# A change to a kernel

A Trainium2 kernel in Tile. Each change is traced through the code before it is run; then its result is given, and at the end why.

## The inputs

From the reference program:

~~~python
D_MODEL = 1024
BATCH = 1
SEQ = 512
DEPTH = 2
DEC_BATCH = 8
DEC_SEQ = 1
PAST_LEN = 2048
PAGE_SIZE = 128
N_A_LAYERS = DEPTH // 2
N_B_LAYERS = DEPTH - N_A_LAYERS
POOL_WINDOWS = (2, 4, 8, 16)
N_POOL_GROUPS = len(POOL_WINDOWS)
POOL_GROUP = D_MODEL // N_POOL_GROUPS
POOL_BUF = max(POOL_WINDOWS) - 1
N_HEADS = 16
N_KV = 4
HPG = N_HEADS // N_KV
HEAD_DIM = D_MODEL // N_HEADS
ROT_DIM = HEAD_DIM // 4
ROPE_THETA = 500000.0
L_CMP = 32
STRIDE = 16
CMP_PARTS = L_CMP // STRIDE
CMP_HIDDEN = 2 * HEAD_DIM
L_SEL = 64
SEL_RATIO = L_SEL // STRIDE
N_SEL = 16
WINDOW = 512
N_BRANCH = 3
D_FF = 4 * D_MODEL
NSA_QBLOCK = 32
RMS_EPS = 1e-6
NEG_INF = -1e30
FORCE_SCORE = 1e9
kernel_name = 'yoco_pool_nsa_step'
_drawn_inputs = setup_inputs
def setup_inputs(seed: int = 0) -> dict:
    key = jax.random.key(seed)
    ks = jax.random.split(key, 24)
    f32 = jnp.float32
    n_pages = PAST_LEN // PAGE_SIZE
    n_used = DEC_BATCH * n_pages
    n_pool = n_used + max(1, n_used // 4)
    win_buf = min(WINDOW, PAST_LEN)
    def nrm(k, shape, s=1.0):
        return jax.random.normal(k, shape, f32) * s
    page_table = jax.random.permutation(ks[6], n_pool)[:n_used].reshape(DEC_BATCH, n_pages).astype(jnp.int32)
    return {
        'x_prompt': nrm(ks[0], (BATCH, SEQ, D_MODEL)),
        'x_sample': nrm(ks[1], (DEC_BATCH, DEC_SEQ, D_MODEL)),
        'state_pool': nrm(ks[2], (N_A_LAYERS, DEC_BATCH, POOL_BUF, D_MODEL)),
        'cache_cmp_kv': nrm(ks[3], (n_pool, PAGE_SIZE, 2, N_KV, HEAD_DIM)),
        'cache_sel_kv': nrm(ks[4], (n_pool, PAGE_SIZE, 2, N_KV, HEAD_DIM)),
        'state_win_kv': nrm(ks[5], (DEC_BATCH, win_buf, 2, N_KV, HEAD_DIM)),
        'page_table': page_table,
        'norm_mix': 1.0 + nrm(ks[7], (DEPTH, D_MODEL), 0.05),
        'norm_ffn': 1.0 + nrm(ks[8], (DEPTH, D_MODEL), 0.05),
        'pool_w': nrm(ks[9], (N_A_LAYERS, N_POOL_GROUPS, POOL_GROUP, POOL_GROUP), POOL_GROUP ** -0.5),
        'pool_scale': 1.0 + nrm(ks[10], (N_A_LAYERS, D_MODEL), 0.1),
        'w_qg': nrm(ks[11], (N_B_LAYERS, D_MODEL, N_HEADS * HEAD_DIM + N_HEADS * N_BRANCH), D_MODEL ** -0.5),
        'w_o': nrm(ks[12], (N_B_LAYERS, N_HEADS * HEAD_DIM, D_MODEL), (N_HEADS * HEAD_DIM) ** -0.5),
        'norm_kv': 1.0 + nrm(ks[13], (D_MODEL,), 0.05),
        'w_kv': nrm(ks[14], (D_MODEL, N_BRANCH * 2 * N_KV * HEAD_DIM), D_MODEL ** -0.5),
        'cmp_pe': nrm(ks[15], (L_CMP, 2, HEAD_DIM), 0.1),
        'cmp_w1': nrm(ks[16], (2, L_CMP, HEAD_DIM, CMP_HIDDEN), (L_CMP * HEAD_DIM) ** -0.5),
        'cmp_w2': nrm(ks[17], (2, CMP_HIDDEN, HEAD_DIM), CMP_HIDDEN ** -0.5),
        'mlp_up': nrm(ks[18], (DEPTH, D_MODEL, D_FF), D_MODEL ** -0.5),
        'mlp_down': nrm(ks[19], (DEPTH, D_FF, D_MODEL), D_FF ** -0.5),
        'norm_final': 1.0 + nrm(ks[20], (D_MODEL,), 0.05),
    }
def setup_inputs(seed=0):
    import zlib
    import numpy as np
    out = dict(_drawn_inputs(seed))
    spreads = {}
    factors = {'cache_sel_kv': 3.282, 'cmp_pe': 3.359}
    for name, (base, spread) in spreads.items():
        noise = np.random.default_rng([zlib.crc32(name.encode()), seed]).standard_normal(out[name].shape)
        drawn = base * np.exp(spread * noise) if base else spread * noise
        out[name] = __import__('jax').numpy.asarray(drawn.astype(out[name].dtype))
    for name, factor in factors.items():
        out[name] = (out[name] * factor).astype(out[name].dtype)
    return out
~~~

## The kernel

This version passes the check below. Parts that the changes do not touch are left out, as marked.

~~~python
import concourse.bass as bass
import concourse.tile as tile
from concourse import mybir
from concourse.bass import ds
F32 = mybir.dt.float32
F32R = mybir.dt.float32r
BF16 = mybir.dt.bfloat16
I32 = mybir.dt.int32
AF = mybir.ActivationFunctionType
OP = mybir.AluOpType
AX = mybir.AxisListType
PSUM = bass.MemoryType.PSUM
P = 128
T = 512
DB = 8
NT = T + DB
NH = NT // 2
CT = 8
NPAGE = 16
NPOOL = 160
# ... lines 21 to 28 stand in the diff
KV_ORDER = (0, 1, 3, 2, 4, 5, 6, 7, 8, 9, 10, 13, 11, 12, 14, 15, 17, 19, 16, 20, 18)
KV_LATER = ((0, 0, 1), (0, 0, 0), (0, 0, 1), (0, 0, 2), (0, 2, 0), (0, 3, 2), (0, 0, 1), (1, 1, 2), (0, 0, 1), (0, 1, 2), (0, 2, 1), (1, 2, 0))
# ... lines 31 to 34 left out
class Buf:
    def __init__(self, kind):
        self.kind, self.users = kind, []
class Op:
    def __init__(self, eng, cost, run, after=(), bufs=(), due=1e9, lag=0.2, bias=0.0):
        self.bias = bias
        self.eng, self.cost, self.run, self.due, self.lag = eng, cost, run, due, lag
        self.after, self.bufs, self.end = [o for o in after if o], bufs, None
        for b in bufs:
            b.users.append(self)
def emit(ops, rings, taken=()):
# ... lines 46 to 104 left out
    after = None
    def __init__(self, pe=None, post=None, prep=None, loads=(), hook=None, free_prep=None, free_pe=None, bar=False):
        self.pe, self.post, self.prep, self.loads, self.hook, self.bar = pe, post, prep, loads, hook, bar
        self.free_prep, self.free_pe = free_prep or {}, free_pe or {}
def trunk(tc, a, o):
    nc = tc.nc
    a_in = a
    V, S, G, TE = nc.vector, nc.scalar, nc.gpsimd, nc.tensor
    pools = {}
    def pool(key, bufs=1, **kw):
        cm = tc.tile_pool(name=key, bufs=bufs, **kw)
        pools[key] = (cm, cm.__enter__())
# ... lines 117 to 122 left out
    con = pool("con")
# ... lines 124 to 127 left out
    hsave = pool("hd", space=bass.MemoryType.DRAM).tile([P, CT, NT], F32, name="hsave")
    ptab = con.tile([1, 2 * DB * NPAGE], I32, name="ptab")
    eps = con.tile([P, 1], F32, name="eps")
    bias_pe = con.tile([P, 2], F32, name="bias_pe")
    masks = con.tile([P, 384], BF16, name="masks")
    identb = con.tile([P, P], BF16, name="identb")
    pe_sb = con.tile([P, 2, 2, 8], F32, name="pe_sb")
    w2 = con.tile([P, 2, 2, 64], F32, name="w2")
    accn = con.tile([P, NT], F32, name="accn")
# ... lines 137 to 147 left out
    def lo_of(out, x, hi):
        V.tensor_tensor(out, x, hi.bitcast(F32), op=OP.subtract)
    class W:
        def __init__(self, src, kt=8, m=128, hi=None, lo=None, home=lambda: (wp, 2)):
# ... lines 152 to 170 left out
    def gemm(ps, w, xs, koff=0, m=128, cols=(0, 1)):
# ... lines 172 to 251 left out
        box = {}
        def pe():
            for i in range(2):
                box[i] = st["aux"]()
                TE.matmul(box[i][:, 0:NH], onesm, accn[:, i * NH:(i + 1) * NH], start=True, stop=True)
# ... lines 257 to 266 left out
    xn = xnp.tile([P, CT, 2, NT], F32R, name="xn")
# ... lines 268 to 284 left out
        box = {}
        def pe():
            box["ps"] = pp.tile([P, 512], F32, name="aux", bufs=2)
            for p in range(2):
                for r in range(8):
                    TE.matmul(box["ps"][:, 0:1], w1u[e, p].raw[:, r], pe_sb[:, e, p, r:r + 1],
                              start=(p == 0 and r == 0), stop=(p == 1 and r == 7))
        def post():
            V.tensor_copy(bias_pe[:, e:e + 1], box["ps"][:, 0:1])
# ... lines 294 to 320 left out
        box = cmpbox.setdefault((b, e), {})
# ... lines 322 to 341 left out
        def pe():
            if rq == 0:
                box["ps"] = pp.tile([P, 512], F32, name="hid", bufs=2)
            for r in range(2):
                for p in range(2):
                    wk = 8 * p + 2 * rq + r
                    for wt, x in ((w1hi, part["hi"]), (w1hi, part["lo"]), (w1lo, part["hi"])):
                        TE.matmul(box["ps"][:, 0:508], wt[:, wk], x[:, r, 4 * p:4 * p + 508],
                                  start=(rq == 0 and r == 0 and p == 0 and wt is w1hi and x is part["hi"]),
                                  stop=(rq == 3 and r == 1 and p == 1 and wt is w1lo))
# ... lines 352 to 376 left out
                box["ps"] = [pp.tile([P, 512], F32, name="hid", bufs=2) for _ in range(2)]
# ... lines 378 to 410 left out
        box = cmpbox[b, e]
        def pe():
            ps = pp.tile([P, 512], F32, name="aux", bufs=2)
            box["ps2"] = ps.rearrange("p (g n) -> p g n", g=4)
            for gh in range(2):
                TE.matmul(box["ps2"][64 * gh:64 * gh + 64, 0:2, 0:127], w2[:, e, 0], box["h"][:, 2 * gh:2 * gh + 2, 0:127],
                          start=True, stop=True, skip_group_check=True)
# ... lines 418 to 460 left out
        box = {}
        def pe():
            box["ps"] = [pp.tile([P, 512], F32, name="aux", bufs=2) for i in range(2)]
            for ct in range(CT):
                for i in range(2):
                    TE.matmul(box["ps"][i][:, 0:NH], onesm, first_sq[ct // 2][:, ct % 2, i * NH:(i + 1) * NH],
                              start=(ct == 0), stop=(ct == CT - 1))
# ... lines 468 to 471 left out
        box = {}
# ... lines 473 to 486 left out
            n = pu.tile([P, 2, 16 + T], F32, name="ws", bufs=2)
# ... lines 488 to 500 left out
        return st["mm"].tile([P, 2, 512], F32, name="mm", bufs=2)
    st["mm"] = pmm
    def gemm_job(w, xs, post, koff=0, m=128, load=True, kind="w"):
        box = {}
        def pe():
            box["ps"] = mm_tile()
            gemm(box["ps"], w, xs() if callable(xs) else xs, koff, m)
# ... lines 508 to 527 left out
            t = pu.tile([P, 2, 16 + T], F32, name="ws", bufs=2) if c < 2 else pu.tile([P, 2, NT], F32, name="wd", bufs=2)
# ... lines 529 to 533 left out
    steps = iter([lambda: squares((0, 1)), lambda: squares((2, 3))] + [f for gi in range(4) for f in pool_steps(gi)])
# ... lines 535 to 551 left out
    def mlp_jobs(l, filler, done, before=lambda: None):
        ap, kind = {}, "w2" if l else "w"
# ... lines 554 to 557 left out
        at = {}
# ... lines 559 to 591 left out
        js.append(Job(hook=lambda: close(*["wz"] * l, "ap")))
        return js
    def last_quarter(xs):
        ws = [W(a["down"][1, 3, ct], home=lambda: (pools["wz"][1], CT)) for ct in range(CT)]
# ... lines 596 to 599 left out
            def pe():
                box["ps"] = mm_tile()
                gemm(box["ps"], ws[ct], xs(), cols=(i,))
            def post():
                V.tensor_add(h[:, ct, sl], h[:, ct, sl], box["ps"][:, i, 0:NH])
# ... lines 605 to 618 left out
            def pe():
                box["ps"] = st["aux"]()
                TE.matmul(box["ps"][:, 0:NH], onesm, accn[:, sl], start=True, stop=False)
                TE.matmul(box["ps"][:, 0:NH], onesm, sq[i][:, sl], start=False, stop=True)
# ... lines 623 to 642 left out
    def spill():
        G.dma_start(hsave, h)
    kb = {}
    def open_b():
        close("pf", "pa")
        kv = pool("kv", side="right")
# ... lines 649 to 655 stand in the diff
        st["tmp"] = rp
        kb["rope"] = rp.tile([P, 2, NT], F32, name="rope")
        nc.sync.dma_start(kb["rope"], a["rope"])
        kt = pool("ktmp")
        kb["X2"] = [kt.tile([P, 8, 2, 33, 4], F32R, name=f"X2_{e}") for e in range(2)]
        for e in range(2):
            G.memset(kb["X2"][e][:, :, :, 32].bitcast(F32), 0.0)
# ... lines 663 to 678 left out
        box = {}
# ... lines 680 to 717 left out
        box = {}
        def pe():
            t = kb["vt", br, gl]
            box["ps"] = st["aux"]()
            for k in range(4):
                TE.transpose(box["ps"][:, 128 * k:128 * k + 128], t[:, 128 * k:128 * k + 128], ident)
            box["pn"] = st["aux"]("hid")
            TE.transpose(box["pn"][0:DB, 0:128], t[:, T:], ident)
# ... lines 726 to 732 left out
    def pcmp_jobs(e):
        box = {}
        ws = [W(a["w1"][e, p]) for p in range(2)]
        def part(p):
            def pe():
                if p == 0:
                    box["ps"] = pp.tile([P, 512], F32, name="hid", bufs=2)[:, 0:256].rearrange("p (c n g) -> p c n g", c=2, n=32)
                for r in range(8):
                    for wt in (ws[p].hi, ws[p].lo):
                        TE.matmul(box["ps"], wt[:, r], kb["X2"][e][:, r, :, p:p + 32],
                                  start=(p == 0 and r == 0 and wt is ws[p].hi), stop=(p == 1 and r == 7 and wt is ws[p].lo))
            def post():
                if p == 0:
                    return
# ... lines 747 to 754 stand in the diff
            if e == 0:
# ... lines 756 to 770 stand in the diff
    def delayed(posts, ds):
# ... lines 772 to 775 left out
    def kvu(br, e, gl):
        return gemm_job(W(a["wkv"][br, e, gl]), xpairs, kv_post(br, e, gl))
# ... lines 778 to 782 left out
    jobs.append(Job(hook=open_b))
# ... lines 784 to 787 left out
    ck0.post = [ck0.post, spill]
    side = [k[0], norm_job(rope_rn), *k[1:6], ck0, k[6], ck1, k[7], cv0, cke, vt_job(1, 0), k[8], cv1, k[9], vt_job(1, 1), cve, k[10], k[11]]
    for x, d in zip(k, KV_LATER):
        x.post = delayed(x.post, d)
# ... lines 792 to 794 left out
    def open_q():
        close("ktmp", "pp")
        qp = pool("qp", side="right")
        kb["QO"] = [con.tile([P, 4, 2, NT], F32R, name="h"), qp.tile([P, 4, 2, NT], F32R, name="QOb")]
        kb["Qpad"] = qp.tile([P, DB, 2, 32], F32, name="Qpad")
        kb["Gt"] = qp.tile([P, 5, 48], F32, name="Gt")
        kb["Gh"] = qp.tile([P, 16, 12], F32, name="Gh")
# ... lines 802 to 810 stand in the diff
        gl, j = divmod(t, 4)
        box = {}
        def evac(ps):
            q, u = box["q"], box["u"] = st["tmp"].tile([P, NT], F32, name="kt", bufs=4), tmp()
            V.stream_shuffle(halves(u), view(ps), SHUF)
            V.tensor_tensor(halves(q), view(ps), halves(kb["rope"][:, 0]), op=OP.mult)
        def turn(E):
# ... lines 818 to 834 left out
        evac, turn, high, new, low = q_steps(t)
# ... lines 836 to 840 left out
    def gate_job():
        box = {}
        def pe():
            ps = box["ps"] = st["aux"]()
            for i in range(5):
                n = 128 if i < 4 else DB
                TE.transpose(ps[0:n, 48 * i:48 * i + 48], kb["gt"][0:48, 128 * i:128 * i + n], ident[0:48, 0:48])
        def post():
            ps, Gt = box["ps"].rearrange("p (i c) -> p i c", c=32), kb["Gt"]
            for rows, cols in ((slice(0, 128), slice(0, 4)), (slice(0, DB), slice(4, 5))):
                src = box["ps"][:, 0:240].rearrange("p (i c) -> p i c", i=5)[rows, cols]
                d = Gt[rows, cols]
                S.activation(d, src, AF.Exp, scale=-1.0)
                V.tensor_scalar(d, d, 1.0, None, op0=OP.add)
# ... lines 855 to 864 stand in the diff
        g, hd, Ps = 2 * s + t // 4, hd_of(t, s), {}
        def mm(out, l, r, start=False, stop=False):
# ... lines 867 to 937 stand in the diff
            X, Y = sc[:, 0], sc[:, 1]
            mm(X, Q(3), K(0, 32, 544), start=True)
            mm(X, Q(3), K(1, 32, 544), stop=True)
# ... lines 941 to 949 stand in the diff
    qs = [gemm_job(W(a["wq"][t]), xpairs, q_post(t) if t < CT - 1 else last_q[0]) for t in range(CT)]
    jobs.append(Job(hook=open_q))
    jobs.append(gemm_job(W(a["wg"], m=48), xpairs, gate_post, m=48))
    def early(k):
        pe, maxima, weights, sums, scale = scores[0][k][1]
        return Job(pe=pe, post=[maxima, weights, lambda: (sums(), scale())])
    for x, d in zip(qs[:-1], Q_LATER):
        x.post = delayed(x.post, d)
    js = [vt_job(2, 0), qs[0], gate_job(), vt_job(2, 1), qs[1], early(2), qs[2], early(1), qs[3], early(0)] + qs[4:]
    jobs += [js[x] for x in Q_ORDER]
    def open_c():
# ... lines 961 to 963 left out
        ab["A"] = [wp.tile([P, 9, 128], F32R, name="wlo", bufs=2) for _ in range(2)]
        for x in ab["A"]:
            G.memset(x[:, 0].bitcast(F32), 0.0)
    jobs.append(Job(hook=open_c))
    run(jobs, 2)
    jobs = []
    PT = {}
    def blocks(p, kind):
        q0, q1 = 2 * p, 2 * p + 1
# ... lines 973 to 987 stand in the diff
                pt = ab["A"][0].rearrange("p b n -> p (b n)")
                ab["A"].reverse()
# ... lines 990 to 1007 stand in the diff
                pt = PT[t, s, p, kind]
                for br, kt, b0, b1 in blocks(p, kind)[1]:
                    for z in range(2):
                        if kind == "A":
                            c0, c1 = (1 + 4 * z + b0) if b0 >= 0 else 0, 1 + 4 * z + b1
# ... lines 1013 to 1021 stand in the diff
            if s == 0:
                ab["ot"] = ab["p"].tile([P, T], F32, name="ot", bufs=2)
            box["ot"] = ab["ot"]
            x = box["x"] = ab["p"].tile([P, T], F32, name="oh", bufs=1)
            S.activation(x[me], ab["pv"][other], AF.Copy)
        def add():
            V.tensor_add(box["ot"][me], ab["pv"][me], box["x"][me])
        def high():
# ... lines 1030 to 1033 left out
    sb = {}
    def open_s():
        sp = sb["p"] = pool("sp")
        sb["S"] = sp.tile([P, 2689], F32, name="S")
# ... lines 1038 to 1042 left out
        G.iota(lane, pattern=[[0, 1]], base=0, channel_multiplier=1)
# ... lines 1044 to 1046 left out
        sb["sm"] = sp.tile([P, 16], F32, name="ssm")
        sb["mx"] = sp.tile([P, 12], F32, name="smx")
        sb["den"] = sp.tile([P, 5], F32, name="sden")
        sb["bias"] = sp.tile([P, 32], F32, name="sbias")
# ... lines 1051 to 1056 left out
        return ab["ps"].tile([P, 512], F32, name="sv", bufs=1)
    def shared():
        return ab["ps"].tile([P, 512], F32, name="pt", bufs=2)
# ... lines 1060 to 1067 left out
    def sc_cmp():
        box = {}
        def pe():
            box["ps"] = own()
            qk16(box["ps"], 127, lambda b, gl: ckT[:, gl, b, 0:127])
        def maxima():
            V.tensor_reduce(sb["sm"][:, 0:1], box["ps"][:, 0:127], axis=AX.X, op=OP.max, negate=True)
        def weights():
            S.activation(sb["S"][:, 0:127], box["ps"][:, 0:127], AF.Exp, bias=sb["sm"][:, 0:1], accum_out=sb["sm"][:, 4:5])
        def scale():
            Pc = sb["S"][:, 0:127]
            V.reciprocal(sb["sm"][:, 8:9], sb["sm"][:, 4:5])
            V.tensor_scalar(Pc, Pc, sb["sm"][:, 8:9], None, op0=OP.mult)
        return pe, maxima, weights, scale
    def sc_imp():
        box = {}
        def pe():
            box["ps"] = own()
            TE.matmul(box["ps"][0:32, 0:127], sb["cs"][:, 0:32], sb["S"][:, 0:127], start=True, stop=True)
        def copy():
            imp = sb["imp"] = sb["p"].tile([32, 128], F32, name="imp")
            V.tensor_copy(imp[:, 0:127], box["ps"][0:32, 0:127])
            V.tensor_scalar(sb["S"][:, 0:127], sb["S"][:, 0:127], sb["gs"][:, 2:3], None, op0=OP.mult)
        def sums():
            imp, sp = sb["imp"], sb["p"]
            def at(x):
                return imp[:, 4 + x:4 + x + 4 * 29 + 1:4]
            sc = sb["sc"] = sp.tile([32, 30], F32, name="bsc")
            offs = [m - n for m in range(4) for n in range(2)]
            V.tensor_tensor(sc, at(offs[0]), at(offs[1]), op=OP.add)
            for x in offs[2:]:
                V.tensor_tensor(sc, sc, at(x), op=OP.add)
        def pair(out, op):
            si = sb["sc"][:, :, None].to_broadcast([32, 30, 30])
            sj = sb["sc"][:, None, :].to_broadcast([32, 30, 30])
            V.tensor_tensor(out, sj, si, op=op)
# ... lines 1104 to 1120 left out
        box = {}
        def pe():
            box["ps"] = own()
            TE.matmul(box["ps"][:, 0:32], sb["cs"][0:32, 32:160], sb["mk"], start=True, stop=True)
        def post():
            V.tensor_scalar(sb["bias"], box["ps"][:, 0:32], -1.0, 1e30, op0=OP.add, op1=OP.mult)
# ... lines 1127 to 1150 left out
    def two(window, z, q, c):
        w = window.rearrange("b c p n -> c p b n") if len(window.shape) == 4 else window.rearrange("b c p i n -> c p b (i n)")
        return w[c - 8, :, z + 4 * q:z + 4 * q + 3:2]
# ... lines 1154 to 1159 left out
        def pe(z):
            if z == 0:
                box["ps"] = own()
            for gl in range(2):
                for q in range(4):
                    b = 2 * q + z
                    TE.matmul(box["ps"][32 * q:32 * q + 32, 0:256], kb["Qpad"][:, b, gl],
                              box[b].rearrange("p i (l n) -> p l i n", l=2)[:, gl],
                              start=(z == 0 and gl == 0), stop=(z == 1 and gl == 1), skip_group_check=True,
                              tile_position=(0, 32 * q))
# ... lines 1170 to 1172 left out
                V.tensor_tensor(dst.rearrange("p (k n) -> p k n", k=4), box["ps"][:, 0:256].rearrange("p (k n) -> p k n", k=4),
                                sb["bias"][:, 4 * c:4 * c + 4, None].to_broadcast([P, 4, 64]), op=OP.add)
            else:
                V.tensor_copy(dst, box["ps"][:, 0:256])
        def maximum():
            x = c if c < 8 else c + 1
            V.tensor_reduce(sb["mx"][:, x:x + 1], sb["S"][:, key_cols(c)], axis=AX.X, op=OP.max)
        return pe, post, maximum
    def sc_new():
        box = {}
        def pe():
            box["ps"] = own()
            for br in range(2):
                qk16(box["ps"][:, br:br + 1], 1, lambda b, gl: kb["KN"][:, br, gl, b:b + 1])
        def post():
            for br, (x, y) in enumerate(((2175, 8), (2688, 11))):
                V.tensor_copy(sb["S"][:, x:x + 1], box["ps"][:, br:br + 1])
                V.tensor_copy(sb["mx"][:, y:y + 1], box["ps"][:, br:br + 1])
# ... lines 1191 to 1194 left out
            V.tensor_reduce(sb["sm"][:, c:c + 1], sb["mx"][:, 0:9] if c == 1 else sb["mx"][:, 9:12], axis=AX.X, op=OP.max, negate=True)
        def weights(i):
            x = sb["S"][:, slice(*PIECES[c][i])]
            S.activation(x, x, AF.Exp, bias=sb["sm"][:, c:c + 1], accum_out=sb["den"][:, 4 * c - 4 + i:4 * c - 3 + i])
# ... lines 1199 to 1201 left out
                V.tensor_reduce(sb["sm"][:, 5:6], sb["den"][:, 0:4], axis=AX.X, op=OP.add)
# ... lines 1203 to 1206 left out
        def scale(i):
            x = sb["S"][:, slice(*PIECES[c][i])]
            V.tensor_scalar(x, x, sb["sm"][:, 8 + c:9 + c], None, op0=OP.mult)
            if i == len(PIECES[c]) - 1:
                V.tensor_scalar(sb["PN"][:, c - 1], sb["cs"][:, 1068:1076], x[:, -1:], None, op0=OP.mult)
        return maximum, weights, total, scale
    def sv_cmp():
        box = {}
        def pe():
            box["ps"] = shared()
            TE.transpose(box["ps"][0:127, 0:128], sb["S"][:, 0:127], ident)
# ... lines 1218 to 1230 left out
        def pe():
            boxt["ps"] = shared()
            for i in range(2):
                TE.transpose(boxt["ps"][:, 128 * i:128 * i + 128], sb["S"][:, n0 + 128 * i:n0 + 128 * i + 128], ident)
# ... lines 1235 to 1244 left out
    def sc_vnew():
        box = {}
        def pe():
            box["ps"] = shared()
            for br in range(2):
                TE.transpose(box["ps"][0:DB, 128 * br:128 * br + 128], sb["PN"][:, br], ident)
# ... lines 1251 to 1265 left out
        def post3():
            x = box["x"] = sb["p"].tile([P, CT, DB], F32, name="sot", bufs=1)
            for s in range(2):
                src = box["ps3"][0:64, 0:128].rearrange("p (b s t) -> p s t b", s=2, t=8)[:, s]
                S.activation(x[64 * s:64 * s + 64], src, AF.Copy)
        def high():
            for i, QO in enumerate(kb["QO"]):
                S.activation(QO[:, :, 0, T:], box["x"][:, 4 * i:4 * i + 4], AF.Copy)
        def low():
            for i, QO in enumerate(kb["QO"]):
                lo_of(QO[:, :, 1, T:], box["x"][:, 4 * i:4 * i + 4], QO[:, :, 0, T:])
        return pe, post, pe2, post2, pe3, post3, high, low
# ... lines 1278 to 1285 stand in the diff
            ops.append(Op(eng, cost, run, after, bufs, **kw))
            return ops[-1]
        def last_queries():
            _, turn, high, new, low = last_q
            x = op("DVE", 2.2, lambda: None)
            x = op("DVE", 1.2, lambda: turn(V), [x], lag=0.3)
            ends = [op("POOL", 0.53, new, [x])]
            for s in range(2):
                y = op("ACT", 0.52, lambda s=s: high(s), [x])
                ends.append(op("DVE", 0.6, lambda s=s: low(s), [y]))
            return op("POOL", 0.01, open_p, ends)
# ... lines 1297 to 1321 stand in the diff
            for p in (1, 0):
                for kind in ("EFAB" if p else "AB"):
# ... lines 1324 to 1342 stand in the diff
            return line[-1][1]
        def moved(n, mb, lag):
# ... lines 1345 to 1360 left out
        tok = Buf("sv")
        pe, maxima, weights, scale = sc_cmp()
        a = pe_op(0.5, 1.73, pe, [opened], bufs=[tok])
        a = op("DVE", 0.2, maxima, [a], [tok])
        a = op("ACT", 0.35, weights, [a], [tok])
        cs = op("DVE", 0.27, scale, [a])
        tok = Buf("sv")
        pe, post = sc_new()
        a = pe_op(0.5, 0.52, pe, [opened], bufs=[tok])
        new = op("DVE", 0.26, post, [a], [tok])
        tok = Buf("sv")
# ... lines 1372 to 1378 stand in the diff
        a = op("PE", 0.06, pe, [a], [tok])
        mask = op("DVE", 0.1, post, [a], [tok])
        maxes = {}
        def keys(c):
            box, tok = {}, Buf("sv")
            pe, post, maximum = sk_steps(c, box)
            a = mask if c < 8 else None
            for z in range(2):
                ls, bufs = loads(c, z, a_in["selk"], a_in["wink"], box)
# ... lines 1388 to 1403 stand in the diff
        ssc = soft(1, [maxes[c] for c in range(8)] + [new])
        pe, post, pe2 = sv_cmp()
        pt, x = Buf("pt"), Buf("spt")
        a = pe_op(0.2, 0.15, pe, [imp], [pt])
        a = op("ACT", 0.16, post, [a], [pt, x])
        sv = Buf("sv")
        first = pe_op(0.5, 0.97, pe2, [a] + [maxes[c] for c in range(10)], [x, sv])
        halfs = []
        for c in ORDER:
# ... lines 1413 to 1419 stand in the diff
                if c >= 8:
                    kept(box, z, c, o["winv"], halfs[-1], bufs)
        pe, post, pe2, post2, pe3, post3, high, low = sc_vnew()
        pt = Buf("pt")
        a = pe_op(0.2, 0.22, pe, [wsc[-1], ssc[-1]], [pt])
        a = op("DVE", 0.33, post, [a], [pt])
        a = pe_op(0.5, 1.7, pe2, [a] + halfs, [sv])
        a = op("DVE", 1.2, post2, [a], [sv])
        pt = Buf("pt")
# ... lines 1429 to 1431 left out
        op("DVE", 0.24, low, [a])
        total, got = sum(w for w, _ in line), 0
        for w, x in line:
            got += w
            x.due = FIRST + got / total * (PERIOD * len(heads) * SPREAD - FIRST)
        for n, w in enumerate(wos):
# ... lines 1438 to 1447 stand in the diff
    attend(wos[:3])
    def open_d():
        nonlocal xn, h
        close("px", "pc", "sp", "at", "at0")
        xp = pool("xnp")
        h = xp.tile([P, CT, NT], F32, name="h2")
        for ct in range(0, CT, 2):
            nc.sync.dma_start(h[:, ct:ct + 2], hsave[:, ct:ct + 2])
        xn = xp.tile([P, CT, 2, NT], F32R, name="xn")
        st["tmp"] = pool("pt")
        pd = pool("pd", space=PSUM)
        st["mm"] = pd
# ... lines 1460 to 1466 left out
    jobs.append(Job(hook=open_d))
# ... lines 1468 to 1472 left out
    jobs.append(Job(hook=lambda: close("qp", "kv", "smp")))
# ... lines 1474 to 1490 left out
    pt = i["page_table"]
# ... lines 1492 to 1530 left out
        at = (288, 256, 608, 576)[q]
# ... lines 1532 to 1572 left out
    kv = g["kv"].reshape(3, 2, 2, 2, 64, NT).transpose(0, 5, 1, 3, 2, 4).reshape(3, NT, 2, 4, 64)
# ... lines 1574 to 1580 left out
~~~

## The check

Each version is built for the chip and then run in the instruction-level simulator with its race detector on. The run must end, and the outputs must be finite and agree with the reference within bounds. A version can fail by a data race, a semaphore race, a deadlock, NaN or inf, wrong values, a read of memory that it has not written, or a refusal by the build. The simulator fills memory that was never written with NaN and refuses most reads of bytes that still belong to an earlier tile. Tile gives a tile its slot at its first write; tiles of one tag take their slots in the order in which the code first writes them, while other ready work may be reordered; a deadlock over slots is found when the kernel is built. The race detector takes semaphore waits and drains, with what follows from them, as order. Queue order serves between TensorE's matmuls and transposes, except in the row-tile case below; on another engine it does not order a compute instruction's write after an earlier compute instruction's read, whatever the distance. It also counts as data races, when nothing orders them, two engines on one PSUM bank and 32-partition quadrant, reads included; two matmuls from different row tiles of one tiling mode into one bank and quadrant; and two Pool instructions in which different Q7 cores both read or both write the same 16 partitions, the cores being counted from each operand's start partition. A wait on an engine's compute instruction covers its earlier compute instructions. Most reads of SBUF or PSUM bytes last written under another tensor's name are refused, padding included.

## Change 1, to the kernel above

~~~diff
--- before.py
+++ after.py
@@ -21,8 +21,8 @@
 SETS = "natural_log_exp_and_others"
 NEG = -1e30
 import itertools
-PERIOD, LATE, FIRST, SPREAD = 13.02, 29.78, 0, 1.08
-BIAS = (6.5, 6.3, 70.3, -31.3, -17.7, -52.9, -24.0)
+PERIOD, LATE, FIRST, SPREAD = 9.6, 19.83, 0, 1.13
+BIAS = (-5.1, 41.5, 86.2, -56.2, -7.5, -52.8, -21.7)
 ORDER = (9, 5, 4, 2, 6, 3, 0, 7, 1, 8)
 LAYER = "sKsKKnKKssKsKsKssKKsusuKKsKKsKsKsKusuKsKsKsKsKKsKsssuKuKsKsKssKKsKuuKK"
 FILLERS = (0, 1, 1, 1, 0, 1, 1, 0, 0, 1, 1, 1, 1, 0, 1, 1, 0, 1, 1, 0, 0, 1, 0, 1, 0, 1, 0, 1, 0, 1, 1, 1, 0, 0, 0, 1, 1, 0, 1, 1, 0, 1, 0, 0, 0, 1, 0, 0, 1, 1, 0, 1, 0, 1, 0, 1, 0, 1, 0, 0, 0, 1, 1, 1)
@@ -649,7 +649,6 @@
         kb["Kd"] = kv.tile([P, 4, 2, 1056], F32R, name="Kd")
         kb["V2"] = kv.tile([P, 2, 4, 4, 128], F32R, name="V2")
         kb["V2c"] = kv.tile([P, 4, 128], F32R, name="V2c")
-        G.memset(kb["V2c"].bitcast(F32), 0.0)
         kb["KN"] = kv.tile([P, 2, 2, DB], F32, name="KN")
         kb["VN"] = kv.tile([DB, 2, 256], F32, name="VN")
         rp = pool("rp")
@@ -747,8 +746,13 @@
                 t = pools["ktmp"][1].tile([P, 32, 4], F32, name="ph", bufs=2)
                 S.activation(t, box["ps"][:, 1], AF.Copy)
                 V.tensor_add(t, t, box["ps"][:, 0])
-                box["h"] = pools["ktmp"][1].tile([P, 4, 32], F32, name="ph", bufs=2)
-                S.activation(box["h"], t.rearrange("p n g -> p g n"), AF.Gelu_apprx_tanh, bias=bias_pe[:, e:e + 1])
+                if e == 0:
+                    box["h"] = pools["ktmp"][1].tile([P, 4, 32], F32, name="ph", bufs=2)
+                    S.activation(box["h"], t.rearrange("p n g -> p g n"), AF.Gelu_apprx_tanh, bias=bias_pe[:, e:e + 1])
+                    return
+                box["h"] = pools["ktmp"][1].tile([P, 4, 4, 32], F32, name="phv", bufs=1)
+                for x in range(4):
+                    S.activation(box["h"][:, :, x], t.rearrange("p n g -> p g n"), AF.Gelu_apprx_tanh, bias=bias_pe[:, e:e + 1])
             return Job(pe=pe, post=post, loads=[("w", ws[p].load)], prep=ws[p].split, free_prep={"w": 1})
         def pe2():
             ps = box["ps2"] = st["aux"]()
@@ -756,15 +760,15 @@
                 TE.matmul(ps[:, 0:128], w2[:, 0].rearrange("p z d -> p (z d)"), box["h"].rearrange("p g n -> p (g n)"), start=True, stop=True)
             else:
                 for g in range(4):
-                    TE.matmul(ps[0:32, 64 * g:64 * g + 64], box["h"][:, g], w2[:, 1, 0], start=True, stop=True, skip_group_check=True)
+                    TE.matmul(ps[:, 64 * g:64 * g + 64], box["h"][:, g].rearrange("p x n -> p (x n)"), w2[:, 1, 0], start=True, stop=True, skip_group_check=True)
         def post2():
             ps = box["ps2"]
             if e == 0:
                 src = ps[:, 0:128].rearrange("p (g n) -> p g n", g=4)
                 hi, lo = kb["Kd"][:, :, 0, 0:32], kb["Kd"][:, :, 1, 0:32]
             else:
-                src = ps[0:32, 0:256].rearrange("p (g n) -> p g n", g=4)
-                hi, lo = kb["V2c"][0:32, :, 0:64], kb["V2c"][0:32, :, 64:128]
+                src = ps[:, 0:256].rearrange("p (g n) -> p g n", g=4)
+                hi, lo = kb["V2c"][:, :, 0:64], kb["V2c"][:, :, 64:128]
             S.activation(hi, src, AF.Copy)
             lo_of(lo, src, hi)
         return [part(0), part(1)], Job(pe=pe2, post=post2)
@@ -802,9 +806,14 @@
         G.memset(kb["Qpad"], 0.0)
         V.tensor_scalar(kb["rope"], kb["rope"], 0.125, None, op0=OP.mult)
         ab["P"] = [pool("at0", side="right")]
+        ab["Pc"] = []
+        new_pc()
         ab["sc"] = pool("pc", space=PSUM, side="right")
         st["aux"] = lambda name="aux": ab["sc"].tile([P, 2, 512], F32, name="sc", bufs=2)[:, 0]
     ab = {}
+    def new_pc():
+        ab["Pc"].append(ab["P"][-1].tile([P, P + 32], F32, name="Pc"))
+        G.memset(ab["Pc"][-1][:, P:], 0.0)
     def QOt(t):
         return kb["QO"][t // 4][:, t % 4]
     def q_steps(t):
@@ -855,10 +864,10 @@
                 V.reciprocal(d, d)
             Gv, Gh = Gt.rearrange("p i (h c) -> p i h c", c=3), kb["Gh"]
             V.tensor_scalar(Gh[:, :, 1], Gv[:, 0, :, 2], rowv, None, op0=OP.mult)
-            for i, col in ((1, 0), (2, 7), (3, 6)):
+            for i, col in ((1, 0), (2, 3), (3, 2)):
                 V.tensor_copy(Gh[:, :, col], Gv[:, i, :, 2])
-            for i, col in enumerate((2, 4, 8, 10)):
-                V.tensor_copy(Gh[:, :, col:col + 2], Gv[:, i, :, 0:2])
+            for i in range(4):
+                V.tensor_copy(Gh[:, :, 4 + 2 * i:6 + 2 * i], Gv[:, i, :, 0:2])
         return Job(pe=pe, post=post)
     hd_of = lambda t, s: ((2 * s + t // 4) * 4 + t % 4)
     def s_jobs(t, s):
@@ -867,71 +876,78 @@
             TE.matmul(out, l, r, start=start, stop=stop, skip_group_check=True)
         def job(pe_of, tiles, todo_of, off):
             box = {}
-            m = {0: 6, 6: 4, 10: 2}[off]
+            m = {0: 8, 8: 2, 10: 2}[off]
+            c0 = 0 if off else 4
             def pe():
                 box["sc"] = sc = ab["sc"].tile([P, 2, 512], F32, name="sc", bufs=2)
                 pe_of(sc, lambda i: QOt(t)[:, s, 128 * i:128 * i + 128], lambda part, c0, c1: kb["Kd"][:, g, part, c0:c1])
             def maxima():
+                ring = ab["P"][s % len(ab["P"])]
                 for i in tiles:
-                    Ps[i] = ab["P", t, s, i] = ab["P"][s % len(ab["P"])].tile([P, 32 + 256 * (i + 1)], F32, name=f"P{i}", bufs=1)
+                    Ps[i] = ab["P", t, s, i] = ring.tile([P, 256 * (i + 1)], F32, name=f"P{i}", bufs=1)
                 sm = box["sm"] = ab["P"][0].tile([P, 3 * m], F32, name=f"sm{off}", bufs=2)
-                todo = box["todo"] = todo_of(box["sc"].rearrange("p a n -> p (a n)"))
-                c = 0
-                for src, outs in todo:
-                    if len(src.shape) == 4:
-                        src = src.rearrange("p k b n -> p b k n")
-                    V.tensor_reduce(sm[:, c:c + len(outs)], src, axis=AX.XY if len(src.shape) == 4 else AX.X, op=OP.max, negate=True)
-                    c += len(outs)
+                flat = box["sc"].rearrange("p a n -> p (a n)")
+                todo = box["todo"] = todo_of(flat)
+                if not off:
+                    pc = ab["P", t, s, "c"] = ab["Pc"][s]
+                    pc = box["pc"] = pc[:, 0:P]
+                    src = flat[:, 0:640].rearrange("p (a n) -> p a n", a=2)[:, :, 0:64].rearrange("p a (b n) -> p a b n", b=2)
+                    mx = sm[:, 0:4].rearrange("p (a b) -> p a b", a=2)
+                    V.tensor_reduce(mx, src, axis=AX.X, op=OP.max, negate=True)
+                    V.tensor_tensor(pc.rearrange("p (a b n) -> p a b n", a=2, b=2), src, mx[:, :, :, None].to_broadcast([P, 2, 2, 32]), op=OP.add)
+                c = c0
+                for src, i in todo:
+                    V.tensor_reduce(sm[:, c:c + 2], src, axis=AX.XY if len(src.shape) == 4 else AX.X, op=OP.max, negate=True)
+                    c += 2
             def weights():
-                sm, c = box["sm"], 0
-                for src, outs in box["todo"]:
-                    for b, (i, c0, c1) in enumerate(outs):
-                        x, dst = (src[:, :, b], Ps[i][:, c0:c1].rearrange("p (k n) -> p k n", n=128)) if len(src.shape) == 4 else (src[:, b], Ps[i][:, c0:c1])
-                        S.activation(dst, x, AF.Exp, bias=sm[:, c:c + 1], accum_out=sm[:, m + c:m + c + 1])
+                sm, c = box["sm"], c0
+                if not off:
+                    S.activation(box["pc"], box["pc"], AF.Exp)
+                for src, i in box["todo"]:
+                    for b in range(2):
+                        dst = Ps[i][:, 128 * (i + 1) * b:128 * (i + 1) * (b + 1)]
+                        if len(src.shape) == 4:
+                            dst = dst.rearrange("p (k n) -> p k n", n=128)
+                        S.activation(dst, src[:, b], AF.Exp, bias=sm[:, c:c + 1], accum_out=sm[:, m + c:m + c + 1])
                         c += 1
             def sums():
                 sm = box["sm"]
+                if not off:
+                    V.tensor_reduce(sm[:, m:m + 4], box["pc"].rearrange("p (c n) -> p c n", n=32), axis=AX.X, op=OP.add)
                 V.reciprocal(sm[:, 2 * m:], sm[:, m:2 * m])
-                V.tensor_mul(sm[:, 2 * m:], sm[:, 2 * m:], kb["Gh"][:, hd, off:off + m])
             def scale():
-                sm, c = box["sm"], 2 * m
-                for src, outs in box["todo"]:
-                    if outs[0][0] == outs[1][0]:
-                        x = Ps[outs[0][0]][:, 32:].rearrange("p (b n) -> p b n", b=2)
-                        G.tensor_tensor(x, x, sm[:, c:c + 2, None].to_broadcast(list(x.shape)), op=OP.mult)
-                    else:
-                        for b, (i, c0, c1) in enumerate(outs):
-                            x = Ps[i][:, c0:c1]
-                            G.tensor_tensor(x, x, sm[:, c + b:c + b + 1].to_broadcast([P, c1 - c0]), op=OP.mult)
+                sm = box["sm"]
+                G.tensor_tensor(sm[:, 2 * m:], sm[:, 2 * m:], kb["Gh"][:, hd, off:off + m], op=OP.mult)
+                c = 2 * m + c0
+                for src, i in box["todo"]:
+                    x = Ps[i].rearrange("p (b n) -> p b n", b=2)
+                    G.tensor_tensor(x, x, sm[:, c:c + 2, None].to_broadcast(list(x.shape)), op=OP.mult)
                     c += 2
+                if not off:
+                    x = box["pc"].rearrange("p (c n) -> p c n", n=32)
+                    G.tensor_tensor(x, x, sm[:, 2 * m:2 * m + 4, None].to_broadcast(list(x.shape)), op=OP.mult)
             return tiles, (pe, maxima, weights, sums, scale)
-        def two(i):
-            n = 128 * (i + 1)
-            return [(i, 32, 32 + n), (i, 32 + n, 32 + 2 * n)]
-        def cmps(*tiles):
-            return [(i, 0, 32) for i in tiles]
         def pair(x):
             return x.rearrange("p (b n) -> p b n", b=2)
         def wide(x):
-            return x.rearrange("p (k b n) -> p k b n", b=2, n=128)
+            return x.rearrange("p (k b n) -> p b k n", b=2, n=128)
         def pe01(sc, Q, K):
             X, Y = sc[:, 0], sc[:, 1]
             mm(X[:, 32:320], Q(0), K(0, 0, 288), start=True)
             mm(X[:, 32:320], Q(0), K(1, 0, 288))
-            mm(Y, Q(1), K(0, 32, 544), start=True)
-            mm(X[:, 0:32], Q(1), K(0, 0, 32))
-            mm(X[:, 0:32], Q(1), K(1, 0, 32))
-            mm(X[:, 0:320], identb, masks[:, 0:320], stop=True)
+            for x, i in ((320, 3), (352, 2), (0, 1)):
+                if i == 1:
+                    mm(Y, Q(1), K(0, 32, 544), start=True)
+                mm(X[:, x:x + 32], Q(i), K(0, 0, 32))
+                mm(X[:, x:x + 32], Q(i), K(1, 0, 32))
+            mm(X[:, 0:384], identb, masks, stop=True)
             mm(Y[:, 256:512], identb, masks[:, 64:320])
             mm(Y, Q(1), K(1, 32, 544), stop=True)
         def pe2(sc, Q, K):
             X, Y = sc[:, 0], sc[:, 1]
-            mm(X[:, 224:512], Q(2), K(0, 0, 288), start=True)
+            mm(X[:, 256:512], Q(2), K(0, 32, 288), start=True)
+            mm(X[:, 256:512], Q(2), K(1, 32, 288), stop=True)
             mm(Y, Q(2), K(0, 288, 800), start=True)
-            mm(X[:, 192:224], Q(3), K(0, 0, 32))
-            mm(X[:, 192:224], Q(3), K(1, 0, 32))
-            mm(X[:, 224:512], Q(2), K(1, 0, 288), stop=True)
-            mm(X[:, 192:256], identb, masks[:, 320:384], stop=True)
             mm(Y[:, 256:512], identb, masks[:, 64:320])
             mm(Y, Q(2), K(1, 288, 800), stop=True)
         def pe3(sc, Q, K):
@@ -941,9 +957,9 @@
             mm(Y, Q(3), K(0, 544, 1056), start=True)
             mm(Y[:, 256:512], identb, masks[:, 64:320])
             mm(Y, Q(3), K(1, 544, 1056), stop=True)
-        return [job(pe01, (0, 1), lambda x: [(pair(x[:, 0:64]), cmps(1, 0)), (pair(x[:, 64:320]), two(0)), (wide(x[:, 512:1024]), two(1))], 0),
-                job(pe2, (2,), lambda x: [(pair(x[:, 192:256]), cmps(3, 2)), (wide(x[:, 256:1024]), two(2))], 6),
-                job(pe3, (3,), lambda x: [(wide(x), two(3))], 10)]
+        return [job(pe01, (0, 1), lambda x: [(pair(x[:, 64:320]), 0), (wide(x[:, 512:1024]), 1)], 0),
+                job(pe2, (2,), lambda x: [(wide(x[:, 256:1024]), 2)], 8),
+                job(pe3, (3,), lambda x: [(wide(x), 3)], 10)]
     heads = [(t, s) for t in range(CT) for s in range(2)]
     scores = [s_jobs(*hd) for hd in heads]
     last_q = q_steps(CT - 1)
@@ -973,15 +989,16 @@
         if kind == "A":
             return [(1, q1, q1), (1, q0, q0), (1, q0, q1), (2, q1, q1)], [(1, q1, -1, 0), (1, q0, 1, 2), (2, q1, -1, 3)]
         if kind == "B":
-            return [(2, q0, q0), (2, q0, q1), (0, 0, q0), (0, 0, q1)], [(2, q0, 0, 1), (0, 0, 2, 3)]
+            return [(2, q0, q0), (2, q0, q1)] + [(0, 1, "c"), (0, 0, "c")] * p, [(2, q0, 0, 1)]
         br = 1 if kind == "E" else 2
         return [(br, 0, q0), (br, 0, q1), (br, 1, q0), (br, 1, q1)], [(br, 0, 0, 1), (br, 1, 2, 3)]
     def t_steps(t, s, p, kind):
         box = {}
+        n = 128 * len(blocks(p, kind)[0])
         def pe():
             ps = box["ps"] = ab["ps"].tile([P, 512], F32, name="pt", bufs=2)
             for x, (br, kt, q) in enumerate(blocks(p, kind)[0]):
-                c = 128 * kt + (0, 32 + 128 * (q + 1), 32)[br]
+                c = 128 * (kt + (q + 1 if br == 2 else 0)) if br else 32 * kt
                 TE.transpose(ps[:, 128 * x:128 * x + 128], ab["P", t, s, q][:, c:c + 128], ident)
         def high():
             if kind == "A":
@@ -990,18 +1007,18 @@
                 box["hi"], box["lo"] = pt[:, 128:640], pt[:, 640:1152]
             else:
                 pt = wp.tile([P, 1024], F32R, name="whi", bufs=2)
-                box["hi"], box["lo"] = pt[:, 0:512], pt[:, 512:1024]
+                box["hi"], box["lo"] = pt[:, 0:n], pt[:, 512:512 + n]
             PT[t, s, p, kind] = pt
-            S.activation(box["hi"], box["ps"], AF.Copy)
+            S.activation(box["hi"], box["ps"][:, 0:n], AF.Copy)
         def low():
-            lo_of(box["lo"], box["ps"], box["hi"])
+            lo_of(box["lo"], box["ps"][:, 0:n], box["hi"])
         return pe, high, low
     def pv_steps(t, s):
         g = 2 * s + t // 4
         def pe(p, kinds):
             if ab.get("pvn") != (t, s):
                 ab["pv"], ab["pvn"] = ab["ps"].tile([P, 512], F32, name="pv", bufs=1), (t, s)
-            first, last = kinds != "AB" or not p, kinds == "AB"
+            first, last = kinds == "EF", kinds == "AB"
             out = ab["pv"][:, 256 * p:256 * p + 256]
             todo = []
             for kind in kinds:
@@ -1013,9 +1030,14 @@
                         else:
                             c0, c1 = 4 * z + b0, 4 * z + b1
                         x = pt.rearrange("p (b n) -> p b n", n=128)[:, c0:c1 + 1:c1 - c0]
-                        todo.append((kb["V2"][:, br - 1, kt, g] if br else kb["V2c"][:, g], x))
-            for n, (l, r) in enumerate(todo):
-                TE.matmul(out, l, r, start=(first and n == 0), stop=(last and n == len(todo) - 1), skip_group_check=True)
+                        todo.append((out, kb["V2"][:, br - 1, kt, g], x))
+                if kind == "B" and p:
+                    for z in range(2):
+                        for i in range(2):
+                            r = slice(64 * i, 64 * i + 32)
+                            todo.append((ab["pv"][:, 256 * i:256 * i + 256], kb["V2c"][r, g], pt[r, 512 * z + 256:512 * z + 512]))
+            for n, (x, l, r) in enumerate(todo):
+                TE.matmul(x, l, r, start=(first and n == 0), stop=(last and n == len(todo) - 1), skip_group_check=True)
         box = {}
         me, other = slice(64 * s, 64 * s + 64), slice(64 - 64 * s, 128 - 64 * s)
         def copy():
@@ -1278,8 +1300,10 @@
     def open_p():
         close("rp", "xnp")
         ab["P"][1] = ab["p"] = pool("at")
+        new_pc()
         st["tmp"] = ab["p"]
         open_s()
+    COST = {"s": (1.6, 0.9, 1.12), "max": (1.6, 0.95, 1.22), "exp": (2.98, 1.6, 1.8), "scale": (2.2, 1.75, 2.2)}
     def attend(wos):
         ops = []
         def op(eng, cost, run, after=(), bufs=(), **kw):
@@ -1297,25 +1321,24 @@
         opened = last_queries()
         x = op("DMA", 0.5, lambda: None, [opened], lag=4.0)
         ready = op("DVE", 0.3, rows_of_pages, [x])
-        taken, pbuf, before = [], {}, None
+        taken, pbuf, before, turn = [], {}, None, {}
         for n, hd in enumerate(heads):
             t, s = hd
             due = PERIOD * (n + 1) + LATE
             kbuf = {k: [Buf(("P", s, i)) for i in scores[n][k][0]] for k in range(3)}
             pbuf.update({i: kbuf[k][x] for k in range(3) for x, i in enumerate(scores[n][k][0])})
+            kbuf[0].append(Buf(("P", s, "c")))
             last = {}
             if n == 0:
                 taken += [b for k in range(3) for b in kbuf[k]]
             for k in (2, 1, 0) if n else ():
                 pe, maxima, weights, sums, scale = scores[n][k][1]
                 sc, sm = Buf("sc"), Buf(("sm", k))
-                a = op("PE", (0.96, 0.83, 0.93)[k], pe, bufs=[sc], bias=BIAS[0])
-                b = op("DVE", (1.13, 1.0, 1.06)[k], maxima, [a, opened if n == 1 else None], [sc, sm] + kbuf[k], bias=BIAS[1])
-                if k == 2:
-                    last["max"] = b
-                c = op("ACT", (2.12, 1.64, 1.33)[k], weights, [b, last.get("max")], [sc, sm] + kbuf[k] + (kbuf[2] if k == 1 else []), bias=BIAS[2])
-                d = op("DVE", 0.18, sums, [c], [sm], bias=BIAS[3])
-                last[k] = op("POOL", (1.98, 2.1, 1.86)[k], scale, [d], [sm] + kbuf[k] + (kbuf[2] if k == 1 else []))
+                a = turn["sc"] = op("PE", COST["s"][k], pe, [turn.get("sc")], bufs=[sc], bias=BIAS[0])
+                b = op("DVE", COST["max"][k], maxima, [a, opened if n == 1 else None], [sc, sm] + kbuf[k], bias=BIAS[1])
+                d = op("ACT", COST["exp"][k], weights, [b], [sc, sm] + kbuf[k], bias=BIAS[2])
+                d = op("DVE", 0.18 if k else 0.45, sums, [d], [sm] + kbuf[k] * (not k), bias=BIAS[3])
+                last[k] = op("POOL", COST["scale"][k], scale, [d], [sm] + kbuf[k])
             pv = Buf("pv")
             pe, copy, add, high, low = pv_steps(t, s)
             prod, xb = {}, {}
@@ -1324,19 +1347,22 @@
                     tp, thi, tlo = t_steps(t, s, p, kind)
                     pt = Buf("pt")
                     x = xb[p, kind] = Buf("lo" if kind == "A" else "hi")
-                    a = op("PE", 0.45, tp, [last.get(1), last.get(2)] if p else [last.get(0)], [pt, pbuf[2 * p], pbuf[2 * p + 1]], bias=BIAS[4])
-                    b = op("ACT", 0.48, thi, [a], [pt, x], bias=BIAS[5])
-                    prod[p, kind] = op("DVE", 0.6, tlo, [b], [pt, x], bias=BIAS[6])
-            a = op("PE", 1.2, lambda pe=pe: pe(1, "EF"), [prod[1, "E"], prod[1, "F"], before], [pv, xb[1, "E"], xb[1, "F"]])
-            b = op("PE", 1.0, lambda pe=pe: pe(1, "AB"), [a, prod[1, "A"], prod[1, "B"]], [pv, xb[1, "A"], xb[1, "B"]])
-            c = op("PE", 1.0, lambda pe=pe: pe(0, "AB"), [b, prod[0, "A"], prod[0, "B"]], [pv, xb[0, "A"], xb[0, "B"]])
+                    m = len(blocks(p, kind)[0])
+                    cmp_b = [last.get(0)] if kind == "B" and p else []
+                    a = turn["pt"] = op("PE", 0.11 * m + 0.02, tp, [turn.get("pt")] + (cmp_b + [last.get(1), last.get(2)] if p else [last.get(0)]),
+                           [pt, pbuf[2 * p], pbuf[2 * p + 1]] + kbuf[0][2:] * len(cmp_b), bias=BIAS[4])
+                    b = op("ACT", 0.25 + 0.09 * m, thi, [a], [pt, x], bias=BIAS[5])
+                    prod[p, kind] = op("DVE", 0.13 + 0.14 * m, tlo, [b], [pt, x], bias=BIAS[6])
+            a = op("PE", 0.95, lambda pe=pe: pe(1, "EF"), [prod[1, "E"], prod[1, "F"], before], [pv, xb[1, "E"], xb[1, "F"]])
+            b = op("PE", 1.42, lambda pe=pe: pe(1, "AB"), [a, prod[1, "A"], prod[1, "B"]], [pv, xb[1, "A"], xb[1, "B"]])
+            c = op("PE", 0.95, lambda pe=pe: pe(0, "AB"), [b, prod[0, "A"], prod[0, "B"]], [pv, xb[0, "A"], xb[0, "B"]])
             oh, before = Buf("oh"), c
             ot = Buf("ot") if s == 0 else ot
-            d = op("ACT", 0.48, copy, [c, opened], [pv, oh, ot])
-            e = op("DVE", 0.6, add, [d], [pv, oh, ot], due=due)
+            d = op("ACT", 0.6, copy, [c, opened], [pv, oh, ot])
+            e = op("DVE", 0.69, add, [d], [pv, oh, ot], due=due)
             if s:
-                f = op("ACT", 0.52, high, [e], [ot])
-                op("DVE", 0.6, low, [f], [ot], due=due)
+                f = op("ACT", 0.63, high, [e], [ot])
+                op("DVE", 0.69, low, [f], [ot], due=due)
         line = []
         def pe_op(w, cost, run, after=(), bufs=()):
             line.append((w, op("PE", cost, run, after, bufs)))
@@ -1372,7 +1398,7 @@
         pe, copy, steps = sc_imp()
         a = pe_op(0.5, 0.43, pe, [cs], [tok])
         imp = a = op("DVE", 0.4, copy, [a], [tok])
-        for f, cost in zip(steps, (0.7, 1.0, 1.0, 1.0, 1.0, 1.1)):
+        for f, cost in zip(steps, (0.9, 1.07, 1.07, 1.5, 1.07, 1.4)):
             a = op("DVE", cost, f, [a])
         tok = Buf("sv")
         pe, post = sc_mask()
@@ -1388,16 +1414,16 @@
                 a = pe_op(1, 1.1, lambda z=z: pe(z), ls + [a], bufs + [tok])
                 if c >= 8:
                     kept(box, z, c, o["wink"], a, bufs)
-            a = op("DVE", 0.34, post, [a], [tok])
-            maxes[c] = op("DVE", 0.33, maximum, [a])
+            a = op("DVE", 0.42, post, [a], [tok])
+            maxes[c] = op("DVE", 0.42, maximum, [a])
         keys(8), keys(9)
         def soft(c, before):
             maximum, weights, total, scale = sc_soft(c)
             a = op("DVE", 0.08, maximum, before)
             n = len(PIECES[c])
-            ws = [op("ACT", 0.6, lambda i=i: weights(i), [a]) for i in range(n)]
+            ws = [op("ACT", 0.95, lambda i=i: weights(i), [a]) for i in range(n)]
             t = op("DVE", 0.2, total, ws)
-            return [op("DVE", 0.35, lambda i=i: scale(i), [t]) for i in range(n)]
+            return [op("DVE", 0.5, lambda i=i: scale(i), [t]) for i in range(n)]
         wsc = soft(2, [maxes[8], maxes[9], new])
         for c in range(8):
             keys(c)
@@ -1413,7 +1439,7 @@
             box, pt, x = {}, Buf("pt"), Buf("spt")
             pe, post, half = sv_steps(c, box)
             a = pe_op(0.2, 0.22, pe, [wsc[0] if c >= 8 else ssc[c // 2], first if c == ORDER[0] else a], [pt])
-            a = op("ACT", 0.27, post, [a], [pt, x])
+            a = op("ACT", 0.4, post, [a], [pt, x])
             for z in range(2):
                 ls, bufs = loads(c, z, a_in["selv"], a_in["winv"], box)
                 halfs.append(pe_op(1, 0.97, lambda z=z, half=half: half(z), ls + [a, first], bufs + [x, sv]))
@@ -1438,10 +1464,10 @@
             x = op("SP", 0.6, w.load, halfs, lag=3.0, due=PERIOD * len(heads))
             if n < 2:
                 hi, lo = Buf("hi"), Buf("lo")
-                x = op("ACT", 0.95, w.high, [x, before], [hi, lo], due=PERIOD * len(heads) + LATE)
-                op("DVE", 1.14, w.low, [x], [hi, lo], due=PERIOD * len(heads) + LATE)
+                x = op("ACT", 1.05, w.high, [x, before], [hi, lo], due=PERIOD * len(heads) + LATE)
+                op("DVE", 1.23, w.low, [x], [hi, lo], due=PERIOD * len(heads) + LATE)
         rings = {"sc": 2, "pt": 2, "pv": 1, "sv": 1, "hi": 2, "lo": 2, "kvs": 6, "oh": 1, "ot": 2, "spt": 3}
-        rings.update({("P", s, i): 1 for s in range(2) for i in range(4)})
+        rings.update({("P", s, i): 1 for s in range(2) for i in (0, 1, 2, 3, "c")})
         rings.update({("sm", k): 2 for k in range(3)})
         return emit(ops, rings, taken)
     wos = [W(a["wo"][ct]) for ct in range(CT)]
~~~

### Trace

1. The hunks in order.
 - Constants `PERIOD, LATE, FIRST, SPREAD, BIAS`: schedule weights only.
 - `open_b`: the memset of `V2c` ([P,4,128] F32R) goes.
 - `pcmp_jobs` post: for `e == 1`, a new tile `phv` [P,4,4,32], bufs 1, holds four copies of the hidden values.
 - `pe2`/`post2`: the output and `V2c` grow from 32 to 128 partitions.
 - `open_q`/`new_pc`/`open_p`: a tile `Pc` [P,160] in pools at0 and at, with columns 128:160 zeroed by Pool.
 - `gate_job`: columns of `Gh` permuted.
 - `s_jobs`: compressed scores move to X columns 0:64 and 320:384, `P{i}` loses 32 columns, the tag sm6 becomes sm8, and the gate product moves to Pool.
 - `blocks`, `t_steps`, `pv_steps`: compressed blocks occur only in kind B with p=1, and new matmuls use `V2c[r, g]`, with new start flags.
 - `attend`: costs, `turn` edges and a ring ("P", s, "c").

2. `V2c` without its memset: is every byte written? `box["h"][:, g].rearrange("p x n -> p (x n)")` gives a stationary operand of 128 columns, so `ps[:, 64 * g:64 * g + 64]` receives 128 partitions holding the same 32 rows four times. `hi, lo = kb["V2c"][:, :, 0:64], kb["V2c"][:, :, 64:128]` covers 128x4x128. All bytes are written under that name. `phv` is filled by x = 0..3, each [P,4,32]; the input `t.rearrange("p n g -> p g n")` has the same shape. Closed.

3. `Pc`: is there an unwritten column? `TE.transpose` reads `c:c + 128` with c = 32*kt, so 0:128 and 32:160. Columns 0:128 come from `tensor_tensor(pc...)` in `maxima`, and 128:160 from `G.memset(ab["Pc"][-1][:, P:], 0.0)` when the pool opens. `ab["Pc"][s]` for s=1 needs `open_p` to have run, and head 1's `maxima` lists `opened`. The lines that give `ab["P"]` a second entry are left out; the assignment `ab["P"][1]` is not new. Closed.

4. Scores in bank X: do start bits hold? `X[:,32:320]` with start=True clears the bank's bits and writes 32:320. The loop then writes 320:352 (Q3), 352:384 (Q2) and 0:32 (Q1); each first write meets clear bits and overwrites, and the second adds. `mm(X[:, 0:384], identb, masks, stop=True)` adds the mask, which is 384 wide. Columns 320:384 previously masked Q3 then Q2, the same order as now. X 384:512 is read by nobody: `todo_of` takes 64:320 and 512:1024, and `src` takes 0:64 and 320:384. In `pe2`, 256 columns from K 32:288 sit at 256:512, so `wide(x[:,256:1024])` is k=3, b=2, n=128. Sound.

5. Indices of `sm` and `Gh`. For off 0, m=8 and c0=4: maxima of the four groups (Q1, Q0, Q3, Q2) in 0:4, tile 0 in 4:6, tile 1 in 6:8; sums in 8:16, of which 8:12 come from the reduce and 12:16 from `accum_out`; reciprocals in 16:24. `Gh` columns are 0 tile 1, 1 tile 0, 2 tile 3, 3 tile 2, then 4+2i. Off 8 and 10 with m=2 take tiles 2 and 3. Every gate meets its group. A wholly masked row gives -1e30 minus -1e30 = 0, hence exp 1, finite. The Pool product starts at partition 0 on all operands, so each core stays on its own 16 partitions. Closed.

6. Transposed blocks for kind B, p=1 (q0=2, q1=3): the list is (2,2,2), (2,2,3), (0,1,"c"), (0,0,"c"), n=512. Block 2 has rows 0:32 = Q0, 32:64 = Q3, 64:96 = Q2, 96:128 = zeros. Block 3 has rows Q1, Q0, Q3, Q2. With r = 0:32, columns 256:512 are Q0, Q1, going to `pv[:, 0:256]`; with r = 64:96 they are Q2, Q3, going to `pv[:, 256:512]`. Values match. For p=0, n=256 and lo sits at 512:768, which `c0 = 4 * z + b0` with z=1 reads as blocks 4 and 5. Correct.

7. Start flags on `pv`, one bank of 512 fp32: `first` is true only for "EF", which runs with p=1 and clears the whole bank. The p=1 AB matmuls then overwrite columns 0:256 by clear bits, and p=0 AB, after b in `c = op("PE", 0.95, ... [b, ...])`, adds. The accumulation is right in arithmetic.

8. Which PE rows do the new matmuls use? `r = slice(64 * i, 64 * i + 32)` with `kb["V2c"][r, g]` and `pt[r, 512 * z + 256:512 * z + 512]`: K is 32, starting at partition 0 for i=0 and 64 for i=1. The Trainium skill, in its TensorE page, says a matmul's row tile follows from where the stationary and moving operands start in SBUF. So i=0 is row tile 0 and i=1 is row tile 64, both of 32 rows, the same mode. The old code read all 128 partitions of `V2c`, zero below row 32, so it had one row tile only.

9. Which bank do they write? M is 128 (`V2c[r, g]` has 128 columns), so each output covers all four quadrants. `ab["pv"][:, 0:256]` and `ab["pv"][:, 256:512]` are halves of one [P,512] F32 tile, 2 KiB, one bank. The list for z=0 and z=1 is (i=0), (i=1), (i=0), (i=1), back to back on TensorE. Disjoint columns do not help: the Trainium skill's PSUM page says different row tiles may not access one bank at the same time, leaves synchronisation to software, and reports a collision error or wrong sums.

10. Does anything order them? All four are issued inside one `pe(1, "AB")` by a plain loop over `todo` with no wait or other engine between them. Between two TensorE instructions on one tile only queue order is kept, and queue order does not serve across row tiles. The `turn` edges and `Buf` lists order whole jobs, not instructions within a job. The question ends in a conflict on every head.

11. Remaining places. The ring for "c" is one slot per s, held by scale and by the kind B transposes through `kbuf[0][2:]`, so reuse by head n+2 waits. The `turn` edges follow emission order per kind and form no cycle among printed lines. Space: `Pc` adds 640 B and four `P{i}` each lose 128 B; `phv` is 2 KiB in ktmp; growth is small. Operand forms (fp32 PSUM input plus SBUF broadcast on Vector; SBUF only on Pool) are legal.

12. Weighing: indices, initialisation and start bits hold, and no build refusal or cycle shows in the printed lines. The fault of steps 8 to 10 does not depend on the schedule: pairs of K=32 matmuls from row tiles 0 and 64 write the same bank and quadrants with nothing ordering them. The forecast is that the race detector reports a PSUM conflict between TensorE writes at the first head's p=1 "AB" product.

Verdict before the run: it fails with a data race (chance of passing: 7 in 100).

### Result

The version failed with a data race.

~~~text
PsumBankConflict: PSUM bank conflict (core 0): PE WRITE(pv_8593) and the earlier PE WRITE(pv_8593) both use PSUM bank 2, partitions 0-31, and nothing orders them: the earlier instruction is PE instruction #5423 and engine PE is only synchronized with PE instructions through #5388. PSUM collision: two Tensor Engine matmuls from different row tiles (stationary operands at SBUF partitions 0 and 64, tiling mode 32x128) write the same PSUM bank quadrant (partitions 0-127 and 0-127) without ordering. The PE array runs different row tiles of one tiling mode concurrently; on trn2 this is NRT error 1004 (PSUM_COLLISION) at 4 or more fp32 columns per matmul and silently wrong sums at 1-2 columns.
Prior Instruction I-8682 :  PE Matmult out=[dt.float32@pv_8593_set:[[512, 128], [1, 256]]] in=[dt.float32r@whi_8609_set+256:[[1024, 32], [1, 256]], dt.float32r@V2c_6882_set:[[512, 32], [1, 128]]] start_tensor_calc=False stop_tensor_calc=False tile_size=(32, 128) tile_position=(0, 0) 
Current Instruction I-8683 :  PE Matmult out=[dt.float32@pv_8593_set+256:[[512, 128], [1, 256]]] in=[dt.float32r@whi_8609_set+65792:[[1024, 32], [1, 256]], dt.float32r@V2c_6882_set+32768:[[512, 32], [1, 128]]] start_tensor_calc=False stop_tensor_calc=False tile_size=(32, 128) tile_position=(64, 0) 
~~~

## Why change 1 failed

Another version passed the same check. Against the failing version (the hunks that bear on the fault; 4 others are left out):

~~~diff
--- before.py
+++ after.py
@@ -648,7 +648,8 @@
         kv = pool("kv", side="right")
         kb["Kd"] = kv.tile([P, 4, 2, 1056], F32R, name="Kd")
         kb["V2"] = kv.tile([P, 2, 4, 4, 128], F32R, name="V2")
-        kb["V2c"] = kv.tile([P, 4, 128], F32R, name="V2c")
+        kb["V2c"] = kv.tile([P, 2, 4, 128], F32R, name="V2c")
+        G.memset(kb["V2c"].bitcast(F32), 0.0)
         kb["KN"] = kv.tile([P, 2, 2, DB], F32, name="KN")
         kb["VN"] = kv.tile([DB, 2, 256], F32, name="VN")
         rp = pool("rp")
@@ -767,8 +768,13 @@
                 src = ps[:, 0:128].rearrange("p (g n) -> p g n", g=4)
                 hi, lo = kb["Kd"][:, :, 0, 0:32], kb["Kd"][:, :, 1, 0:32]
             else:
-                src = ps[:, 0:256].rearrange("p (g n) -> p g n", g=4)
-                hi, lo = kb["V2c"][:, :, 0:64], kb["V2c"][:, :, 64:128]
+                for i in range(2):
+                    r = slice(64 * i, 64 * i + 32)
+                    src = ps[r, 0:256].rearrange("p (g n) -> p g n", g=4)
+                    hi, lo = kb["V2c"][r, i, :, 0:64], kb["V2c"][r, i, :, 64:128]
+                    S.activation(hi, src, AF.Copy)
+                    lo_of(lo, src, hi)
+                return
             S.activation(hi, src, AF.Copy)
             lo_of(lo, src, hi)
         return [part(0), part(1)], Job(pe=pe2, post=post2)
@@ -998,7 +1002,7 @@
         def pe():
             ps = box["ps"] = ab["ps"].tile([P, 512], F32, name="pt", bufs=2)
             for x, (br, kt, q) in enumerate(blocks(p, kind)[0]):
-                c = 128 * (kt + (q + 1 if br == 2 else 0)) if br else 32 * kt
+                c = 128 * (kt + (q + 1 if br == 1 else 0)) if br else 32 * kt
                 TE.transpose(ps[:, 128 * x:128 * x + 128], ab["P", t, s, q][:, c:c + 128], ident)
         def high():
             if kind == "A":
@@ -1034,8 +1038,7 @@
                 if kind == "B" and p:
                     for z in range(2):
                         for i in range(2):
-                            r = slice(64 * i, 64 * i + 32)
-                            todo.append((ab["pv"][:, 256 * i:256 * i + 256], kb["V2c"][r, g], pt[r, 512 * z + 256:512 * z + 512]))
+                            todo.append((ab["pv"][:, 256 * i:256 * i + 256], kb["V2c"][:, i, g], pt[:, 512 * z + 256:512 * z + 512]))
             for n, (x, l, r) in enumerate(todo):
                 TE.matmul(x, l, r, start=(first and n == 0), stop=(last and n == len(todo) - 1), skip_group_check=True)
         box = {}
~~~

The added loop in `pv_steps` puts four matmuls into `todo`, with `r = slice(64 * i, 64 * i + 32)`. The operands `kb["V2c"][r, g]` and `pt[r, ...]` therefore have 32 rows starting at partition 0 for i=0 and at partition 64 for i=1. The message prints this as `tile_size=(32, 128)`, `tile_position=(0, 0)` for I-8682 and `(64, 0)` for I-8683. V2c has 128 columns, so each output covers partitions 0-127. The halves 0:256 and 256:512 of `pv` make one 2 KiB bank. Nothing stands between consecutive `todo` entries, and queue order does not serve across row tiles. The rule is in the message, and the Trainium skill's PSUM page states it too.

The repair makes V2c `[P, 2, 4, 128]`, zeroes it, and writes copy i into rows `64 * i` to `64 * i + 31` of plane i only. The matmuls then take `kb["V2c"][:, i, g]` against `pt[:, ...]`. All contract over 128 rows from partition 0, so only one row tile exists and the zero rows drop the other blocks. This cures the conflict. The kernel before the change was protected the same way: zeroed V2c, all 128 rows read.

The fault is real on a chip: at 256 fp32 columns the skill page gives PSUM_COLLISION, error 1004.

The trace in hindsight. Steps 8 to 10 decided it, and their cause is the reported one: row tiles 0 and 64, one bank, no order.

Step 12 is false in "indices, initialisation and start bits hold". The old offsets `(0, 32 + 128 * (q + 1), 32)[br]` put branch 1 in the second half of `P{i}`; the failing line `(q + 1 if br == 2 else 0)` puts branch 2 there, while `weights` keeps the halves' order. For (1, 3, 3) it reads column 384, where 128 * (3 + 4) = 896 is due. Branch probabilities thus meet the wrong `V2` plane, giving likely wrong values (not run). The passing version has `br == 1`. Step 6 checked the source columns of the compressed blocks only, and step 1 did not list the changed branch offset.

Step 3 leaned on left-out lines for `ab["P"]`, and step 11 formed no space total.

To carry over. When a matmul's operands are cut to 32-row slices at different start partitions, check whether the outputs share a PSUM bank and quadrant. When an offset table is rewritten as a condition, evaluate old and new for each branch.
